# A change to a kernel

A Trainium2 kernel in Tile. Each change is traced through the code before it is run; then its result is given, and at the end why.

## The inputs

From the reference program:

~~~python
D_MODEL = 1024
BATCH = 1
SEQ = 512
DEPTH = 2
LRU_WIDTH = D_MODEL
LRU_BLOCKS = 8
LRU_BLOCK_W = LRU_WIDTH // LRU_BLOCKS
CONV_W = 4
LRU_C = 8.0
MLA_HEADS = 8
QK_NOPE = 128
QK_ROPE = 64
QK_HEAD = QK_NOPE + QK_ROPE
V_HEAD = D_MODEL // MLA_HEADS
Q_RANK = 256
KV_RANK = 128
ROPE_THETA = 10000.0
Q_BLOCK = 128
D_FF = -(-8 * D_MODEL // (3 * 256)) * 256
EPS = 1e-6
D_IN = LRU_WIDTH + Q_RANK + KV_RANK + QK_ROPE + 2 * D_MODEL
IN_SPLIT_POINTS = (LRU_WIDTH,
                   LRU_WIDTH + Q_RANK,
                   LRU_WIDTH + Q_RANK + KV_RANK,
                   LRU_WIDTH + Q_RANK + KV_RANK + QK_ROPE,
                   LRU_WIDTH + Q_RANK + KV_RANK + QK_ROPE + D_MODEL)
DEPTH_2 = 1
D_MIX = D_MODEL
MLSTM_WIDTH = D_MIX // 2
MLSTM_HEADS = 4
MLSTM_HEAD_DIM = MLSTM_WIDTH // MLSTM_HEADS
MLSTM_CHUNK = 64
CONV_WIDTH = 4
POOL_WIDTH = D_MIX - MLSTM_WIDTH
POOL_WINDOWS = (2, 4, 8, 16)
POOL_GROUPS = len(POOL_WINDOWS)
N_EXPERTS = 32
TOP_K = 4
def setup_inputs(seed=0):
    out = dict(first_inputs(seed))
    for name, value in second_inputs(seed + 1).items():
        if name != "x":
            out[name + "_2"] = value
    return out
def setup_inputs(seed=0):
    import zlib
    import numpy as np
    out = dict(_drawn_inputs(seed))
    spreads = {}
    factors = {'lru_ba': 8.0,
     'lru_bx': 4.388,
     'q_norm_g': 8.0,
     'kv_norm_g': 5.631,
     'ig_b_2': 64.0,
     'b_gate_2': 8.0,
     'b_up_2': 24.771,
     'b_down_2': 8.0,
     'head_norm_g_2': 2.855}
    for name, (base, spread) in spreads.items():
        noise = np.random.default_rng([zlib.crc32(name.encode()), seed]).standard_normal(out[name].shape)
        drawn = base * np.exp(spread * noise) if base else spread * noise
        out[name] = __import__('jax').numpy.asarray(drawn.astype(out[name].dtype))
    for name, factor in factors.items():
        out[name] = (out[name] * factor).astype(out[name].dtype)
    return out
~~~

## The kernel

This version passes the check below. Parts that the changes do not touch are left out, as marked.

~~~python
import numpy as _np
import concourse.bass as bass
import concourse.tile as tile
from concourse import mybir
from contextlib import ExitStack
F32 = mybir.dt.float32
F32R = mybir.dt.float32r
BF16 = mybir.dt.bfloat16
I32 = mybir.dt.int32
U32 = mybir.dt.uint32
AF = mybir.ActivationFunctionType
OP = mybir.AluOpType
# ... lines 13 to 15 left out
P = 128
T = 512
# ... lines 18 to 25 left out
HALF = (slice(0, T // 2), slice(T // 2, T))
# ... lines 27 to 35 left out
def _constants():
# ... lines 37 to 59 left out
    c[:, C_CAP:C_CAP + NE] = _np.array([sum(s) for s in SLOTS])[None, :]
    c[:, C_FEW:C_FEW + NE] = _np.array([sum(s) for s in FEW[0]])[None, :]
# ... lines 62 to 173 left out
class _Kernel:
# ... lines 175 to 196 left out
        self.nc.tensor.matmul(ps, l, r, start=first, stop=last)
# ... lines 198 to 201 left out
    def split(self, src, hi, lo):
        self.nc.scalar.activation(hi, src, AF.Copy)
        self.nc.vector.tensor_sub(lo, src, hi.bitcast(F32))
    def load(self, n):
        nc = self.nc
        while self.next < len(COLS) and len(self.ready) < n:
# ... lines 208 to 210 left out
            lo = self.st.tile([P, 1024], F32R, tag="wlo", name="wlo", bufs=3)
            raw = self.st.tile([P, 1024], F32, tag="raw", name="raw", bufs=self.nraw)
            nc.sync.dma_start(raw[:, :c], self.a["ws"][self.off[i]:self.off[i] + P * c].rearrange("(p c) -> p c", p=P))
            self.split(raw[:, :c], hi[:, :c], lo[:, :c])
            self.ready.append((hi, lo))
    def stream(self):
        self.load(3)
        if self.aside:
            self.aside.pop(0)()
        return self.ready.pop(0)
    def pair_steps(self, rhs, ps):
        ps += [self.acc(), self.acc()]
        n = len(rhs)
        for k0 in range(0, n, 4):
            hi, lo = self.stream()
            for k in range(k0, min(k0 + 4, n)):
                for m in range(2):
                    c = ((k - k0) * 2 + m) * P
                    self.lin(ps[m], (hi[:, c:c + P], lo[:, c:c + P]), rhs[k], k == 0, k == n - 1)
            yield
    def pair_mm(self, rhs):
        ps = []
        for _ in self.pair_steps(rhs, ps):
# ... lines 234 to 239 left out
    def pair_halves(self, rhs, after=None):
        n = len(rhs)
        w = self.take((n + 3) // 4)
        ps = [self.acc(), self.acc()]
        for z in range(2):
# ... lines 245 to 247 left out
            for k, r in enumerate(rhs):
                hi, lo = w[k // 4]
                for m in range(2):
                    c = (k % 4 * 2 + m) * P
                    self.lin(ps[m][:, s], (hi[:, c:c + P], lo[:, c:c + P]), (r[0][:, s], r[1][:, s]), k == 0, k == n - 1)
# ... lines 253 to 255 left out
    def rsqrt(self, src, n, eps, w):
        nc = self.nc
        v = self.sm(w, "rv%d" % w)
        nc.vector.tensor_scalar(v, src, 1.0 / n, eps, op0=OP.mult, op1=OP.add)
        return self.rsqrt_of(v, w)
    def rsqrt_of(self, v, w):
# ... lines 262 to 267 left out
        for _ in range(3):
# ... lines 269 to 282 left out
    def colsum(self, tiles, n=4):
        ps = self.aux()
# ... lines 285 to 289 left out
    def bcast(self, col, n=4, ps=None):
# ... lines 291 to 294 left out
        if ps is None:
# ... lines 296 to 298 left out
    def square_into(self, s, src, first, scale=1.0):
        nc = self.nc
        if first:
            nc.scalar.activation(s, src, AF.Square, scale=scale)
        else:
            q = self.tmp.tile([P, T], F32, tag="sq", name="sq", bufs=2)[:, :src.shape[1]]
            nc.scalar.activation(q, src, AF.Square, scale=scale)
# ... lines 306 to 430 left out
    def lead(self, h):
        nc, tc = self.nc, self.tc
        qs = self.aux()
        for k in range(KD):
            q = self.t()
            nc.scalar.activation(q, self.X[k], AF.Square)
            for j in range(4):
                w = slice(j * P, (j + 1) * P)
                self.mm(qs[:, w], q[:, w], self.ones, j == 0 and k == 0, j == 3 and k == KD - 1)
        rb = self.bcast(self.inv_rms(qs.rearrange("p (j q) -> p j q", j=4)[:, :, 0], 4))
        ps = [self.acc(), self.acc(), self.acc(), self.pts(), self.pts(), self.pts()]
        with tc.tile_pool(name="ada0", bufs=1, reuse_waits="tile", side="right") as pool:
            for k in range(KD):
# ... lines 444 to 450 left out
                self.norm_tile(0, 0, 1, k, rb, slice(0, T))
                for m in range(6):
                    hi, lo = w[m // 2]
                    c = (k % 4 * 2 + m % 2) * P
                    self.lin(ps[m], (hi[:, c:c + P], lo[:, c:c + P]), h[k], k == 0, k == KD - 1)
# ... lines 456 to 479 left out
    def pair(self, pool, shape, tag, bufs=1):
# ... lines 481 to 491 left out
    def mixer(self, l, h, ps):
        nc, tc = self.nc, self.tc
        with ExitStack() as c:
# ... lines 495 to 507 left out
            def norm_q(x):
                self.norm_small([r for r, _ in x], [q for _, q in x], 256,
# ... lines 510 to 526 left out
            def gated(c):
                for f in (2 * c, 2 * c + 1):
                    nc.vector.scalar_tensor_tensor(YA[f], sga.pop(f), 1.0, YA[f], op0=OP.add, op1=OP.mult)
# ... lines 530 to 540 left out
            def attend(f):
                po = self.attend(pa, heads[f // 2], f % 2, sc.pop(f))
                av[f] = self.t()
                nc.vector.scalar_tensor_tensor(av[f], sgb.pop(f), 1.0, po, op0=OP.add, op1=OP.mult)
# ... lines 545 to 550 left out
            steps = {"x": lru_in, "q": lambda n: norm_q([squares(p) for p in (self.pair_mm(h) if l else ps[4:])]),
# ... lines 552 to 554 left out
                     "y": lambda f: nc.gpsimd.tensor_add(YA[f], YA[f], av.pop(f))}
# ... lines 556 to 561 left out
            if l == 0:
                while self.aside:
                    self.aside.pop(0)()
# ... lines 565 to 580 left out
    def residual(self, m, ps, g, s=slice(0, T)):
        x = self.X[m][:, s]
        self.nc.vector.scalar_tensor_tensor(x, ps, g, x, op0=OP.mult, op1=OP.add)
    def square_x(self, m, s=slice(0, T)):
# ... lines 585 to 639 left out
    def proj_k(self, pool, hd, ckv):
        hd["w"] = wh, wl = self.stream()
        hd["k"] = []
        for i in range(2):
            ps = self.acc()
            c = slice(i * P, (i + 1) * P)
# ... lines 646 to 649 left out
    def proj_v(self, pool, hd, ckv):
        wh, wl = hd["w"]
        V = self.pair(pool, [P, 4, 256], "V")
        for jj in range(2):
            ps = self.acc()
            for j in range(2):
                s = slice((2 * jj + j) * P, (2 * jj + j + 1) * P)
# ... lines 657 to 661 left out
    def scores(self, pool, hd, i, kr):
        nc = self.nc
        pt = [self.pts() for _ in range(3)]
        nc.vector.memset(pt[2][:, 256:384], 0.0)
        for b in range(4):
            n = (b + 1) * P
            nn = max(n, 256)
            qs = slice(b * P, (b + 1) * P)
# ... lines 670 to 686 left out
    def attend(self, pool, hd, i, pt):
# ... lines 688 to 694 left out
        for j in range(4):
            src, o, n = ((0, 0, 512), (1, 0, 384), (2, 0, 256), (2, 256, 256))[j]
            v = slice(i * P, (i + 1) * P)
            self.lin(po[:, T - n:], (V[0][:, j, v], V[1][:, j, v]),
                     (pts[src][0][:, o:o + n], pts[src][1][:, o:o + n]), j == 0, j == 3)
        return po
    def ffn(self, l, h, pool, fill, done):
        nc = self.nc
        for half in range(2):
# ... lines 704 to 712 left out
            for m in range(0, KD, 2):
                if l == 0 and half and m == KD - 2:
                    self.last_pair(acts, 0, 40, (1, 0, 1))
                    break
# ... lines 717 to 830 left out
    def second_mixer(self):
        nc, tc = self.nc, self.tc
        h = list(zip(self.hh, self.hl))
        with ExitStack() as c:
# ... lines 835 to 843 left out
            for kk in range(0, KD, 2):
                hi, lo = self.stream()
# ... lines 846 to 850 left out
                for i in range(2):
                    for j in range(4):
                        s = slice(j * P, (j + 1) * P)
                        self.lin(ps[j], (h[kk + i][0][:, s], h[kk + i][1][:, s]),
                                 (hi[:, 512 * i:512 * i + 512], lo[:, 512 * i:512 * i + 512]),
# ... lines 856 to 950 left out
    def head_scores(self, pool, hd, q, k, M, E, sel):
# ... lines 952 to 958 left out
        for j in range(4):
            n = T - j * P
            nn = max(n, 256)
            s = slice(j * P, (j + 1) * P)
# ... lines 963 to 976 left out
    def head_sums(self, pool, hd, V, M, E, sel):
# ... lines 978 to 983 left out
        v = slice(n_ * P, (n_ + 1) * P)
# ... lines 985 to 1054 left out
    def split_rows(self, out, src):
        nc, g = self.nc, slice(NE, 2 * NE)
        nc.scalar.activation(out, src, AF.Copy)
        nc.vector.tensor_sub(out[g], src[g], out[g].bitcast(F32))
# ... lines 1059 to 1068 left out
    def router_tiles(self, m):
# ... lines 1070 to 1075 left out
        for k in (m, m + 1):
            f, g = slice(k * P, (k + 1) * P), slice((k - m) * P, (k - m + 1) * P)
# ... lines 1078 to 1083 left out
        f = slice(m * P, (m + 2) * P)
# ... lines 1085 to 1099 left out
        for j in range(4):
            nc.vector.scalar_tensor_tensor(lg[:, j], lp[:, NE * j:NE * j + NE], r[:, j:j + 1], self.rows[:, 8:8 + NE],
                                           op0=OP.mult, op1=OP.add)
            nc.vector.max(m8[:, j], lg[:, j])
            nc.vector.max_index(i8[:, j], m8[:, j], lg[:, j])
        ix = keep([P, 4, 4], "ix")
        nc.vector.tensor_copy(ix, i8[:, :, 0:4])
        for j in range(4):
            nc.scalar.activation(self.XN[:, j], self.XN[:, j], AF.Copy, scale=r[:, j:j + 1])
            nc.scalar.dma_start(self.H2[j * P:(j + 1) * P, :], self.XN[:, j])
        eq = rt.tile([P, 16, NE], F32, tag="XT", name="eq", bufs=2)
        nc.vector.tensor_tensor(eq, ix.rearrange("p j k -> p (j k)")[:, :, None].to_broadcast([P, 16, NE]),
                                e32[:, None, :].to_broadcast([P, 16, NE]), op=OP.is_equal)
        sel = keep([P, 4, NE], "sel")
        nc.vector.reduce_sum(sel, eq.rearrange("p (j k) e -> p j e k", k=4), axis=AX.X)
        selb = keep([P, 4, 3, NE], "selb", BF16)
        nc.vector.tensor_copy(selb, sel[:, :, None, :].to_broadcast([P, 4, 3, NE]))
        pp = self.pts()
        for j in range(4):
            for i in range(j + 1):
                self.mm(pp[:, NE * j:NE * j + NE], self.trib if i == j else self.onesb, selb[:, i, 0], j == 0, False)
        for j in range(4):
            self.mm(pp[:, 4 * NE:5 * NE], self.onesb, selb[:, j, 0], False, j == 3)
        pc = self.pts()
        for j in range(4):
            self.mm(pc[0:96, 0:1], selb[:, j].rearrange("p a e -> p (a e)"), self.onesb[:, 0:1], j == 0, j == 3)
        g4 = keep([P, 4, 4], "g4")
        nc.vector.tensor_sub(g4, m8[:, :, 0:4], m8[:, :, 0:1].to_broadcast([P, 4, 4]))
        nc.scalar.activation(g4, g4, AF.Exp)
        self.pos = hold([P, 4, NE], "pos")
        nc.vector.scalar_tensor_tensor(self.pos, pp[:, 0:4 * NE].rearrange("p (j e) -> p j e", j=4), 1.0, sel, op0=OP.add,
                                       op1=OP.mult)
        nc.vector.tensor_scalar(self.pos, self.pos, -1.0, None, op0=OP.add)
        self.cc = hold([96, 1], "cc")
        nc.vector.tensor_copy(self.cc, pc[0:96, 0:1])
        self.krow = hold([P, NE], "krow")
        nc.vector.scalar_tensor_tensor(self.krow, pp[:, 4 * NE:5 * NE], 32.0, cst[:, C_KEY:C_KEY + NE], op0=OP.mult,
                                       op1=OP.subtract)
        gs = keep([P, 4], "gs")
        nc.vector.reduce_sum(gs, g4, axis=AX.X)
        nc.vector.tensor_scalar(gs, gs, 1.702, None, op0=OP.mult)
        nc.vector.reciprocal(gs, gs)
        nc.vector.tensor_mul(g4, g4, gs[:, :, None].to_broadcast([P, 4, 4]))
        nc.vector.tensor_mul(eq, eq, g4.rearrange("p j k -> p (j k)")[:, :, None].to_broadcast([P, 16, NE]))
        self.G = hold([P, 4, 3, NE], "G")
        nc.vector.reduce_sum(self.G[:, :, 0], eq.rearrange("p (j k) e -> p j e k", k=4), axis=AX.X)
        nc.gpsimd.tensor_copy(self.G[:, :, 1:3], self.G[:, :, 0:1].to_broadcast([P, 4, 2, NE]))
        self.gate0 = hold([P, 4, 6], "gate0", BF16)
        self.parts(self.gate0[:, :, 0:3], self.G[:, :, 0, 0], keep([P, 4], "gr0"))
        nc.gpsimd.tensor_copy(self.gate0[:, :, 3:6], self.tok)
    def parts(self, out, src, tmp):
        nc = self.nc
        for i in range(3):
            z = out[i] if isinstance(out, list) else out[..., i]
            nc.vector.tensor_copy(z, tmp if i else src)
            if i < 2:
                nc.vector.tensor_sub(tmp, tmp if i else src, z)
    def rank(self, tp):
        nc, cst, rp, mo = self.nc, self.cst, self.rp, self.mo
        hold = lambda shape, name, dt=F32: rp.tile(shape, dt, name=name)
        keep = lambda shape, name, dt=F32: tp.tile(shape, dt, name=name)
        bank = lambda: self.ps2.tile([P, T], F32, tag="gu", name="gu", bufs=4)
        e32, p32 = cst[:, C_E32:C_E32 + NE], cst[:, C_P32:C_P32 + 1]
        t0 = bank()
        for j in range(4):
            nc.tensor.transpose(t0[0:NE, j * P:(j + 1) * P], self.pos[:, j], self.ident)
        pT = mo.tile([P, T], F32R, tag="g", name="pT", bufs=2)[0:NE]
        nc.scalar.activation(pT, t0[0:NE], AF.Copy)
        t1 = bank()
        for j in range(4):
            nc.tensor.transpose(t1[0:96, j * P:(j + 1) * P], self.G[:, j].rearrange("p a e -> p (a e)"), self.ident)
        self.gT = gT = mo.tile([P, T], F32R, tag="g", name="gT", bufs=2)[0:96]
        kc = keep([96, 1], "kc")
        nc.vector.scalar_tensor_tensor(kc, self.cc, 32.0, cst[0:96, C_KEYC:C_KEYC + 1], op0=OP.mult, op1=OP.subtract)
        cmp_ = keep([96, NE], "cmp")
        nc.vector.tensor_scalar(cmp_, self.krow[0:96], kc, None, op0=OP.is_gt)
        rk = keep([96, 1], "rk")
        nc.vector.reduce_sum(rk, cmp_, axis=AX.X)
        self.perm = hold([96, NE], "perm", F32R)
        nc.vector.tensor_scalar(self.perm, e32[0:96], rk, None, op0=OP.is_equal)
        pb = keep([NE, NE], "permb", BF16)
        nc.vector.tensor_copy(pb, self.perm[0:NE].bitcast(F32))
        t2 = bank()
        self.mm(t2[0:1, 0:NE], self.p32b[0:NE], pb, True, True)
        self.order = hold([1, NE], "order", I32)
        nc.vector.tensor_copy(self.order, t2[0:1, 0:NE])
        self.orderf = hold([1, NE], "orderf")
        nc.vector.tensor_copy(self.orderf, t2[0:1, 0:NE])
        self.split_rows(gT, t1[0:96])
        t3 = bank()
        for j in range(4):
            self.mm(t3[:, NE * j:NE * j + NE], pT[:, j * P:(j + 1) * P], self.perm[0:NE], j == 0, j == 3)
        self.posS = hold([P, 4, NE], "posS")
        nc.vector.tensor_copy(self.posS, t3[:, 0:4 * NE].rearrange("p (j e) -> p j e", j=4))
        self.posB = hold([P, 4, NE], "posB")
        nc.vector.tensor_scalar(self.posB, self.posS, -128.0, None, op0=OP.add)
        t4 = bank()
        for j in range(4):
            self.mm(t4[:, NE * j:NE * j + NE], gT[0:64, j * P:(j + 1) * P], self.perm[0:64], j == 0, j == 3)
        self.gates = hold([P, 4, NE, 6], "gates", BF16)
        nc.gpsimd.tensor_copy(self.gates[..., 3:6], self.tok[:, :, None, :].to_broadcast([P, 4, NE, 3]))
        self.parts(self.gates[..., 0:3], t4[:, 0:4 * NE].rearrange("p (j e) -> p j e", j=4),
                   mo.tile([P, 4, NE], F32, tag="bs", name="gr", bufs=4))
        cnt = mo.tile([NE, P], F32R, tag="bs", name="cnt", bufs=4)
        nc.gpsimd.tensor_copy(cnt, self.cc[0:NE].to_broadcast([NE, P]))
        t5 = bank()
        self.mm(t5[:, 0:NE], cnt, self.perm[0:NE], True, True)
        self.count = hold([P, NE], "count")
        nc.vector.tensor_copy(self.count, t5[:, 0:NE])
        over = keep([1, NE], "over")
        nc.vector.tensor_tensor(over, self.count[0:1], cst[0:1, C_FEW:C_FEW + NE], op=OP.is_gt)
        most = keep([1, 1], "most")
        nc.vector.reduce_max(most, over, axis=AX.X)
        self.many = hold([1, 1], "many", I32)
        nc.vector.tensor_copy(self.many, most)
    def down_bias_rows(self):
        nc, mo = self.nc, self.mo
        b = mo.tile([P, D], F32, tag="yy", name="bd", bufs=3)[0:96]
        for i in range(3):
            nc.scalar.dma_start(b[NE * i:NE * i + NE].rearrange("e (q c) -> e q c", q=4),
                                self.a["bias"][:, 2].rearrange("(e q) c -> e q c", q=4))
        self.bd = mo.tile([P, D], F32R, tag="yy", name="bdr", bufs=3)[0:96]
        nc.scalar.activation(self.bd, b, AF.Copy, scale=1.702)
        g = slice(2 * NE, 3 * NE)
        nc.vector.scalar_tensor_tensor(self.bd[g], b[g], 1.702, self.bd[g].bitcast(F32), op0=OP.mult, op1=OP.subtract)
    def down_bias(self, j):
        nc = self.nc
        y = self.mo.tile([P, D], F32, tag="yy", name="yb", bufs=3)
        for n in range(2):
            p, w = self.ps2.tile([P, T], F32, tag="dn", name="dn", bufs=2), slice(n * T, (n + 1) * T)
            self.mm(p, self.gT[:, j * P:(j + 1) * P], self.bd[:, w], True, True)
            nc.scalar.activation(y[:, w], p, AF.Copy)
        nc.gpsimd.dma_start(self.acc_d[j * P:(j + 1) * P, :], y, accum_op=OP.add)
    def overflow_list(self):
        nc, cst, rp, mo = self.nc, self.cst, self.rp, self.mo
        e32, cap = cst[:, C_E32:C_E32 + NE], cst[:, C_CAP:C_CAP + NE]
        sh = [P, 16, NE]
        w = [self.slot() for _ in range(3)]
        nb, end, beg, ex, oe, zero = (w[0][:, 64 * i:64 * i + NE] for i in range(6))
        nc.vector.tensor_sub(ex, self.count, cap)
        nc.vector.tensor_scalar(nb, ex, 0.5, None, op0=OP.is_gt)
        for c in (128.5, 256.5, 384.5):
            nc.vector.scalar_tensor_tensor(nb, ex, c, nb, op0=OP.is_gt, op1=OP.add)
        nc.vector.memset(zero, 0.0)
        nc.vector.tensor_tensor_scan(end, nb, zero, initial=0.0, op0=OP.add, op1=OP.add)
        nc.vector.tensor_sub(beg, end, nb)
        self.nover = rp.tile([1, 1], I32, name="nover")
        nc.vector.tensor_copy(self.nover, end[0:1, NE - 1:NE])
        m, q = (x.rearrange("p (i e) -> p i e", e=NE) for x in w[1:])
        it = e32[:, 0:16, None].to_broadcast(sh)
        row = lambda x: x[:, None, :].to_broadcast(sh)
        nc.vector.tensor_tensor(m, it, row(beg), op=OP.is_ge)
        nc.vector.tensor_tensor(q, it, row(end), op=OP.is_lt)
        nc.vector.tensor_mul(m, m, q)
        self.orank = rp.tile([P, 16], F32, name="orank")
        nc.vector.tensor_mul(q, m, row(e32))
        nc.vector.reduce_sum(self.orank, q, axis=AX.X)
        self.obase = rp.tile([P, 16], F32, name="obase")
        nc.vector.tensor_sub(q, it, row(beg))
        nc.vector.scalar_tensor_tensor(q, q, 128.0, row(cap), op0=OP.mult, op1=OP.add)
        nc.vector.tensor_mul(q, q, m)
        nc.vector.reduce_sum(self.obase, q, axis=AX.X)
        nc.vector.tensor_mul(q[0:1], m[0:1], self.orderf[:, None, :].to_broadcast([1, 16, NE]))
        nc.vector.reduce_sum(oe[0:1, 0:16], q[0:1], axis=AX.X)
        self.oexp = rp.tile([1, 16], I32, name="oexpi")
        nc.vector.tensor_copy(self.oexp, oe[0:1, 0:16])
    def overflow(self):
        nc, tc, mo = self.nc, self.tc, self.mo
        SP = mybir.EngineType.SP
        e32 = self.cst[:, C_E32:C_E32 + NE]
        n = nc.values_load(self.nover[0:1, 0:1], min_val=0, max_val=16)
        with tc.For_i(0, n, 1) as it:
            w = lambda shape, name, dt=F32: mo.tile(shape, dt, name=name, tag=name)
            rk, ba, ei = w([P, 1], "o_rk"), w([P, 1], "o_ba"), w([1, 1], "o_ei", I32)
            nc.vector.tensor_copy(rk, self.orank[:, bass.ds(it, 1)])
            nc.vector.tensor_copy(ba, self.obase[:, bass.ds(it, 1)])
            nc.vector.tensor_copy(ei, self.oexp[:, bass.ds(it, 1)])
            e = nc.values_load(ei[0:1, 0:1], engines=(SP,), min_val=0, max_val=NE - 1)
            m = w([P, NE], "o_m")
            nc.vector.tensor_scalar(m, e32, rk, None, op0=OP.is_equal)
            q = w([P, 4, NE], "o_q")
            mb = m[:, None, :].to_broadcast([P, 4, NE])
            nc.vector.tensor_mul(q, self.posS, mb)
            pos = w([P, 4], "o_pos")
            nc.vector.reduce_sum(pos, q, axis=AX.X)
            nc.vector.tensor_scalar(pos, pos, ba, None, op0=OP.subtract)
            g = w([P, 4, 6], "o_gate", BF16)
            nc.vector.tensor_copy(g[:, :, 3:6], self.tok)
            part = w([P, 4], "o_part")
            for i in range(3):
                nc.vector.tensor_mul(q, self.gates[:, :, :, i], mb)
# ... lines 1291 to 1296 left out
            bs = mo.tile([96, P], BF16, tag="bs", name="bs", bufs=4)
# ... lines 1298 to 1309 left out
            self.catch_up()
# ... lines 1311 to 1316 left out
                                    pos[:, :, None, None].to_broadcast([P, 4, 2, n]), op=OP.is_equal)
        else:
            b["oh"] = b["oh"][:, :, 0:n]
            nc.vector.tensor_tensor(b["oh"], cst[:, None, C_IO:C_IO + n].to_broadcast([P, 4, n]),
                                    pos[:, :, None].to_broadcast([P, 4, n]), op=OP.is_equal)
        return b
    def find(self, b, gate):
        nc, cst, mo = self.nc, self.cst, self.mo
        rows, n = b["n"], P if b["twin"] else b["n"]
        ip = self.tps()
        for j in range(4):
            self.mm(ip[0:n, 0:6], b["oh"][:, j], gate(j), j == 0, j == 3)
        s = self.sm(6, "ips")
        nc.scalar.activation(s[0:n], ip[0:n, 0:6], AF.Copy)
        q = self.sm(1, "iq")
        nc.vector.tensor_scalar(q[0:n], s[0:n, 5:6], cst[0:n, C_NPAD:C_NPAD + 1], cst[0:n, C_PAD:C_PAD + 1], op0=OP.mult,
                                op1=OP.add)
        b["idx"] = self.small.tile([P, 1], I32, tag="idx", name="idx", bufs=6)
        nc.vector.scalar_tensor_tensor(b["idx"][0:n], s[0:n, 3:4], s[0:n, 4:5], q[0:n], op0=OP.add, op1=OP.add)
        self.ng += 1
        b["x"] = x = self.xgs[:, self.ng % XG]
        nc.gpsimd.indirect_dma_start(out=x[0:rows], out_offset=None, in_=self.H2[:, :],
                                     in_offset=bass.IndirectOffsetOnAxis(ap=b["idx"][0:rows, 0:1], axis=0),
                                     bounds_check=T - 1, oob_is_err=False)
        b["g"] = self.small.tile([P, 1], F32, tag="gsl", name="gsl", bufs=6)
        nc.vector.scalar_tensor_tensor(b["g"][0:n], s[0:n, 0:1], s[0:n, 1:2], s[0:n, 2:3], op0=OP.add, op1=OP.add)
    def fetch(self, b):
        nc, mo, n = self.nc, self.mo, b["n"]
        turned = lambda tp, k, i: nc.tensor.transpose(tp[:, i * n:(i + 1) * n], b["x"][0:n, k * P:(k + 1) * P],
                                                      self.ident[0:n, 0:n])
        def small():
            tp = self.tps()
            for k in range(KD):
                turned(tp, k, k)
            if b["twin"]:
                b["xt"] = xt = mo.tile([P, KD, n], F32, tag="xf", name="xf", bufs=2)
                nc.scalar.activation(xt.rearrange("p k s -> p (k s)"), tp, AF.Copy)
            else:
                b["xt"] = xt = mo.tile([P, KD, P], F32R, tag="xn", name="xn", bufs=1)
                self.split(tp.rearrange("p (k s) -> p k s", k=KD), xt[:, :, 0:n], xt[:, :, n:P])
        def part(c):
            if c == 0:
                self.nx += 1
                b["xt"] = [x[:, self.nx % 2] for x in self.xts]
            tp = self.tps()
            for k in range(4):
                turned(tp, 4 * c + k, k)
            self.split(tp, *(x[:, 512 * c:512 * c + 512] for x in b["xt"]))
        return [small] if n == 64 else [lambda: part(0), lambda: part(1)]
    def rings(self, z):
        nraw, nw = (NRAW - RAW0, AHEAD + 1 - EARLY) if z else (RAW0, EARLY)
        self.raws += list(self.wp[z].tile([P, nraw, 2048], F32, name="raw").rearrange("p n c -> n p c"))
        self.ws += list(self.wp[z].tile([P, nw, 2, 1024], F32R, name="w").rearrange("p n h c -> n p h c"))
    def tps(self):
        return self.ps2.tile([P, T], F32, tag="tps", name="tps", bufs=2)
    def chunks(self, e, whole=False):
        return [[(self.wrow("wgu", e, 4 * n + c), whole) for c in range(4)] for n in range(2)] + [
            (self.wrow("wd", e, c), whole) for c in ((0, 2, 1, 3) if whole else range(4))]
    def queue(self, srcs):
# ... lines 1376 to 1386 stand in the diff
                nc.sync.dma_start(self.raw, src)
            raw = self.raw[:, 1024 * i:1024 * i + 1024]
            if whole:
                self.halves.append((raw, None))
                continue
            w = self.ws[self.nsplit % (AHEAD + 1)]
            self.nsplit += 1
# ... lines 1394 to 1401 stand in the diff
            self.later.pop(0)()
    def product(self, p, b, x, k, w, first, last):
        n, (hi, lo) = b["n"], w
        if n == 64:
            if first:
                self.mm(p, x[:, k], hi, True, False)
            self.mm(p[0:n], x[:, k, 0:n], lo, False, False)
            if not first:
                self.mm(p, x[:, k], hi, False, last)
        else:
            s = slice(k * P, (k + 1) * P)
            self.lin(p, (x[0][:, s], x[1][:, s]), (hi, lo), first, last)
    def gate_up(self, n, bsel, blocks, among=()):
        nc, mo = self.nc, self.mo
        among = list(among)
        if blocks[0]["twin"]:
            return self.gate_up_twin(n, bsel, blocks[0], among)
        ps = [[self.ps2.tile([P, T], F32, tag="gu", name="gu", bufs=4) for _ in range(2)] for _ in blocks]
        for c in range(4):
            for i in range(2):
                wt = self.weights()
                k = 2 * c + i
                for p, b in zip(ps, blocks):
                    for s in range(2):
                        w = slice(s * T, (s + 1) * T)
                        self.product(p[s], b, b["xt"], k, [x if x is None else x[:, w] for x in wt], k == 0, k == KD - 1)
                        if k == 0:
                            o = s * D + n * T
                            self.mm(p[s][0:b["n"]], bsel[:, 0:b["n"]], self.bias[:, o:o + T], False, False)
                self.step(among, k)
        for p, b in zip(ps, blocks):
            b["u%d" % n] = self.slot()[0:b["n"]]
            self.later += self.gated(p, b["n"], b["u%d" % n])
    def step(self, among, k):
        while among and (among[0][0] <= k or k == KD - 1):
            among.pop(0)[1]()
    def gate_up_twin(self, n, bsel, b, among):
        p = self.ps2.tile([P, T], F32, tag="gu", name="gu", bufs=4)
        for k in range(KD):
            w, _ = self.weights()
            for s in range(2):
                r = p[64 - 64 * s:128 - 64 * s]
                self.mm(r, b["xt"][:, k], w[:, s * T:(s + 1) * T], k == 0, k == KD - 1)
            if k == 0:
                for s in range(2):
                    o = s * D + n * T
                    self.mm(p[64 - 64 * s:128 - 64 * s], bsel[:, 0:64], self.bias[:, o:o + T], False, False)
            self.step(among, k)
        b["u%d" % n] = u = self.slot()[0:64]
        g = self.mo.tile([P, T], F32, tag="g", name="g", bufs=2)[0:64]
        nc = self.nc
        self.later += [lambda: nc.scalar.activation(g, p[64:P], AF.Silu, scale=1.702),
                       lambda: nc.vector.tensor_scalar(u, p[0:64], 8.0, -6.0, op0=OP.min, op1=OP.max),
                       lambda: nc.vector.scalar_tensor_tensor(u, g, SILU7, u, op0=OP.min, op1=OP.mult)]
    def gated(self, p, m, u):
        nc = self.nc
        g = self.mo.tile([P, T], F32, tag="g", name="g", bufs=2)[0:m]
        s = [g, u] if m < P else p
        def total(i):
            if m < P:
                nc.scalar.activation(s[i], p[i][m:P], AF.Copy)
                nc.vector.tensor_add(s[i], p[i][0:m], s[i])
        def up():
            total(1)
            nc.vector.tensor_scalar(u, s[1], 8.0, -6.0, op0=OP.min, op1=OP.max)
        return [lambda: total(0), lambda: nc.scalar.activation(g, s[0], AF.Silu, scale=1.702), up,
                lambda: nc.vector.scalar_tensor_tensor(u, g, SILU7, u, op0=OP.min, op1=OP.mult)][0 if m < P else 1:]
    def turn(self, blocks, n):
        nc, mo = self.nc, self.mo
        self.catch_up()
        for b in blocks:
            m, u = b["n"], b["u%d" % n]
            tp = self.tps()
            for k in range(4):
                nc.tensor.transpose(tp[:, k * m:(k + 1) * m], u[:, k * P:(k + 1) * P], self.ident[0:m, 0:m])
            if b["twin"]:
                h = mo.tile([P, 4, m], F32, tag="hf", name="hf", bufs=3)
                nc.scalar.activation(h.rearrange("p k s -> p (k s)"), tp[:, 0:256], AF.Copy)
            elif m == 64:
                h = mo.tile([P, T], F32R, tag="hTh", name="hn", bufs=4).rearrange("p (k s) -> p k s", k=4)
                self.split(tp[:, 0:256].rearrange("p (k s) -> p k s", k=4), h[:, :, 0:m], h[:, :, m:P])
            else:
                h = self.pair(mo, [P, T], "hT", bufs=4)
                self.split(tp, *h)
            b["h%d" % n] = h
    def down(self, n, blocks):
        nc, mo = self.nc, self.mo
        ps = [self.ps2.tile([P, T], F32, tag="dn", name="dn", bufs=2) for _ in blocks]
        for c in range(2):
            for i in range(2):
                wt = self.weights()
                for z in range(2):
                    k, w = 2 * i + z, slice(z * T, (z + 1) * T)
                    for p, b in zip(ps, blocks):
                        self.product(p, b, b["h%d" % c], k, [x[:, w] for x in wt], c == 0 and k == 0, c == 1 and k == 3)
        for p, b in zip(ps, blocks):
            if n == 0:
                b["y"] = mo.tile([P, D], F32, tag="yy", name="yy", bufs=3)
            self.later += self.scaled(p, b, n)
        if len(blocks) > 1:
            self.catch_up()
    def down_twin(self, b):
        nc = self.nc
        p = self.ps2.tile([P, T], F32, tag="dn", name="dn", bufs=2)
        rows = (p[0:64], p[64:P])
        for c in range(2):
            w = [self.weights()[0] for _ in range(4)]
            for k in range(4):
                x = slice(k % 2 * T, k % 2 * T + T)
                for z in range(2):
                    self.mm(rows[z], b["h%d" % c][:, k], w[2 * z + k // 2][:, x], c == 0 and k == 0, c == 1 and k == 3)
        b["y"] = y = self.mo.tile([P, D], F32, tag="yy", name="yy", bufs=3)
        def scale(z):
            nc.scalar.activation(y[0:64, z * T:(z + 1) * T], rows[z], AF.Copy, scale=b["g"][64 * z:64 * z + 64])
        self.later += [lambda: scale(0), lambda: scale(1), lambda: self.scatter(b)]
    def scatter(self, b):
        m = b["n"]
        self.nc.gpsimd.indirect_dma_start(out=self.acc_d[:, :],
                                          out_offset=bass.IndirectOffsetOnAxis(ap=b["idx"][0:m, 0:1], axis=0),
                                          in_=b["y"][0:m], in_offset=None, compute_op=OP.add)
    def scaled(self, p, b, n):
        nc, m = self.nc, b["n"]
        y = b["y"][0:m, n * T:(n + 1) * T]
        def low():
            nc.scalar.activation(y, p[m:P], AF.Copy)
        def scale():
            if m == P:
                nc.scalar.activation(y, p, AF.Copy, scale=b["g"])
            else:
                nc.vector.tensor_add(y, p[0:m], y)
                nc.scalar.activation(y, y, AF.Copy, scale=b["g"][0:m])
        return ([low] if m < P else []) + [scale] + ([lambda: self.scatter(b)] if n else [])
    def wrow(self, name, e, c):
        return self.a[name][bass.ds(e, 1), c].rearrange("a p c -> p (a c)")
    def first_weights(self):
        self.todo, self.halves, self.later, self.nsplit, self.nload = [], [], [], 0, 0
        self.raws, self.ws = [], []
        self.rings(0)
        self.chosen = [self.chunks(0)]
        self.queue(self.chosen[0][0] + self.chosen[0][1])
        self.split_ahead(EARLY)
    def experts(self):
        nc, mo = self.nc, self.mo
        self.rings(1)
        self.us, self.nu, self.nx = mo.tile([P, 4, T], F32, name="u"), 0, 0
        self.xts = self.pair(mo, [P, 2, D], "xt")
        self.xgs, self.ng = mo.tile([P, XG, D], F32, name="xg"), 0
        nc.gpsimd.memset(self.xgs, 0.0)
        b = self.block(self.pos[:, :, 0], P)
        self.find(b, lambda j: self.gate0[:, j])
        self.split_ahead(AHEAD + 1)
        self.down_bias_rows()
        with self.tc.tile_pool(name="rank", bufs=1, reuse_waits="tile") as tp:
            self.rank(tp)
        for j in range(4):
            self.down_bias(j)
        for f in self.fetch(b):
            f()
        cur = self.selector(NE - 1), [b]
        self.gate_up(0, *cur)
        self.catch_up()
        many = nc.values_load(self.many[0:1, 0:1], min_val=0, max_val=1)
        state = lambda: (list(self.todo), list(self.halves), self.nsplit, self.nload, self.raw, self.nu, self.nx, self.ng)
        kept, first = state(), dict(b)
        with self.tc.If(many == 0) as fits:
            self.ranked(cur, *FEW)
        with fits.Else():
            self.todo, self.halves, self.nsplit, self.nload, self.raw, self.nu, self.nx, self.ng = kept
            b.clear()
            b.update(first)
            self.ranked(cur, SLOTS, RANKS, True)
            self.overflow()
    def selector(self, r):
        bs = self.mo.tile([96, P], BF16, tag="bs", name="bs", bufs=4)
        self.nc.gpsimd.tensor_copy(bs, self.perm[:, r:r + 1].bitcast(F32).to_broadcast([96, P]))
        return bs
    def ranked(self, cur, slots, ranks, more=False):
        nc, mo = self.nc, self.mo
        SP = mybir.EngineType.SP
        order = list(self.chosen)
        def blocks_of(r):
            return [self.block(p[:, :, r], n, slots[r] == (64,)) for p, n in zip((self.posS, self.posB), slots[r])]
        def start(r, blocks):
            for b in blocks:
                self.find(b, lambda j: self.gates[:, j, r])
            e = nc.values_load(self.order[0:1, r:r + 1], engines=(SP,), min_val=0, max_val=NE - 1)
            order.append(self.chunks(e, slots[r] == (64,)))
            return self.selector(r), blocks
        def down(blocks):
            if blocks[0]["twin"]:
                return self.down_twin(blocks[0])
            for n in range(2):
                self.down(n, blocks)
        def tiles(blocks, us):
            c = sum(0.9 if b["twin"] else 1.4 if b["n"] == P else 0.95 for b in blocks)
            return max(0, min(KD - 1, int(us / c)))
# ... lines 1598 to 1604 stand in the diff
            for f in self.fetch(nxt[1][0]):
                f()
            for i in range(1, NE):
                prev, cur = cur, nxt
                self.queue(order[i - 1][2:] + order[i][1])
                among = [(tiles(cur[1], 4), lambda: self.turn(prev[1], 1))]
                if i + 1 < NE:
                    r = ranks[i]
                    found, got = blocks_of(r), []
                    among.insert(0, (tiles(cur[1], 2), lambda: got.append(start(r, found))))
                self.gate_up(0, *cur, among)
                if i + 1 < NE:
                    nxt = got[0]
                    self.queue(order[i + 1][0])
                else:
                    self.queue(order[i][2:])
                if i == 1 and more:
                    self.overflow_list()
                down(prev[1])
                self.gate_up(1, *cur, [(0, lambda: self.turn(cur[1], 0))] +
                             (fetches(cur[1], nxt[1], 4) if i + 1 < NE else []))
            self.catch_up()
            self.turn(cur[1], 1)
            down(cur[1])
            self.catch_up()
    def finish_start(self):
        self.nf = self.mo.tile([P, D], F32, tag="xn", name="nf", bufs=1)
        self.nc.scalar.dma_start(self.nf, self.a["nfrow"].to_broadcast([P, D]))
    def finish(self):
        nc, mo = self.nc, self.mo
        xs = []
        for j in range(4):
            if j % 2 == 0:
                w = self.raws[j // 2]
            x = w[:, D * (j % 2):D * (j % 2) + D]
            (nc.scalar if j % 2 else nc.sync).dma_start(x, self.acc_d[j * P:(j + 1) * P, :])
            xs.append(x)
        for j, x in enumerate(xs):
            q = mo.tile([P, D], F32, tag="yy", name="yy", bufs=3)
            s = self.sm(1, "fs")
            if j % 2:
                nc.vector.scalar_tensor_tensor(q, x, 1.0, x, op0=OP.mult, op1=OP.mult, accum_out=s)
            else:
                nc.scalar.activation(q, x, AF.Square, accum_out=s)
            r = self.inv_rms(s, 1, 1e-5)
            nc.vector.scalar_tensor_tensor(x, x, r, self.nf, op0=OP.mult, op1=OP.mult)
# ... lines 1651 to 1656 stand in the diff
EARLY = 2
CU = 1
CV = 6
SGB = 2
AHEAD = 3
SLOTS = [(128, 128)] * 2 + [(128, 64)] * 5 + [(128,)] * 9 + [(64,)] * 15 + [(128,)]
RANKS = [16, 17, 0, 18, 7, 19, 1, 20, 21, 8, 22, 2, 9, 23, 3, 24, 25, 4, 26, 27, 5, 28, 10, 11, 29, 6, 30, 12, 13, 14, 15]
FEW = ([(128, 128)] * 2 + [(128, 64)] * 3 + [(128,)] * 6 + [(64,)] * 20 + [(128,)],
       [11, 0, 12, 13, 5, 14, 2, 15, 16, 6, 17, 18, 1, 19, 20, 7, 21, 22, 3, 23, 24, 8, 25, 26, 4, 27, 28, 9, 29, 10, 30])
def _build(tc, a, out):
    with ExitStack() as ctx:
        k = _Kernel(ctx, tc, a, out)
        k.dram = ctx.enter_context(tc.tile_pool(name="dram", bufs=1, space=DRAM))
        routed, router = ExitStack(), ExitStack()
        pool = lambda n, **kw: tc.tile_pool(name=n, bufs=1, reuse_waits="tile", **kw)
        with pool("psum", space=PSUM) as k.psum:
            with ExitStack() as dense:
                k.main = dense.enter_context(pool("main"))
                k.tmp = dense.enter_context(pool("tmp"))
                k.st = dense.enter_context(pool("stream"))
                k.right = ExitStack()
                with pool("tables") as k.tab:
                    k.setup()
                    k.first_block()
                with k.right:
                    y = k.second_mixer()
                k.rp = routed.enter_context(pool("routed", side="right"))
                k.wp = [routed.enter_context(pool("weights0", side="right"))]
                k.first_weights()
                k.router_start(router.enter_context(pool("router", side="right")), k.rp)
                k.out_mixer(y, k.router_tiles)
            k.route(k.rp)
            router.close()
        k.mo = ctx.enter_context(pool("moe"))
        k.wp.append(ctx.enter_context(pool("weights1")))
        k.ps2 = ctx.enter_context(pool("psum2", space=PSUM))
        k.experts()
        k.finish_start()
        k.finish()
        routed.close()
def kernel(**inputs):
    import concourse.bacc as _bacc
    from concourse.bass_utils import run_bass_kernel_spmd as _run
    nc = _bacc.Bacc("TRN2", target_bir_lowering=False, num_devices=1)
    laid = _layout(inputs)
    arrays, a = {}, {}
    for name, v in laid.items():
        arrays["in_" + name] = v
        a[name] = nc.dram_tensor("in_" + name, v.shape, mybir.dt.from_np(v.dtype), kind="ExternalInput").ap()
    out = nc.dram_tensor("out_0_dram", (1, T, D), F32, kind="ExternalOutput").ap()
    with tile.TileContext(nc) as tc:
        _build(tc, a, out)
    r = _run(nc, [arrays], core_ids=[0])
    return r.results[0]["out_0_dram"]
~~~

## The check

Each version is built for the chip and then run in the instruction-level simulator with its race detector on. The run must end, and the outputs must be finite and agree with the reference within bounds. A version can fail by a data race, a semaphore race, a deadlock, NaN or inf, wrong values, a read of memory that it has not written, or a refusal by the build. The simulator fills memory that was never written with NaN and refuses most reads of bytes that still belong to an earlier tile. Tile gives a tile its slot at its first write; tiles of one tag take their slots in the order in which the code first writes them, while other ready work may be reordered; a deadlock over slots is found when the kernel is built.

## Change 1, to the kernel above

~~~diff
--- before.py
+++ after.py
@@ -1376,11 +1376,8 @@
         self.todo += [(s, i, w) for s, w in srcs for i in range(2)]
     def split_ahead(self, n):
         nc = self.nc
-        while self.todo and len(self.halves) < 2 * NRAW - 6:
-            src, i, whole = self.todo[0]
-            if not whole and sum(lo is not None for _, lo in self.halves) >= n:
-                break
-            self.todo.pop(0)
+        while self.todo and len(self.halves) < n:
+            src, i, whole = self.todo.pop(0)
             if i == 0:
                 self.raw = self.raws[self.nload % NRAW]
                 self.nload += 1
@@ -1394,8 +1391,8 @@
             self.split(raw, w[:, 0], w[:, 1])
             self.halves.append((w[:, 0], w[:, 1]))
     def weights(self):
+        self.catch_up(CU + len(self.later) // CV)
         self.split_ahead(AHEAD + 1)
-        self.catch_up(CU + len(self.later) // CV)
         return self.halves.pop(0)
     def catch_up(self, n=None):
         for _ in range(len(self.later) if n is None else min(n, len(self.later))):
@@ -1598,7 +1595,7 @@
         def fetches(cur, nxt, us):
             k = tiles(cur, us)
             return [(k + i, f) for i, f in enumerate([f for b in nxt for f in self.fetch(b)])]
-        with self.tc.manual_schedule(engines={mybir.EngineType.PE}):
+        with self.tc.manual_schedule(engines=IN_ORDER):
             nxt = start(ranks[0], blocks_of(ranks[0]))
             self.queue(order[1][0])
             self.gate_up(1, *cur, [(0, lambda: self.turn(cur[1], 0))])
@@ -1651,6 +1648,7 @@
             (nc.scalar if j % 2 else nc.sync).dma_start(self.out[0, j * P:(j + 1) * P, :], x)
 SILU7 = 11.914 / (1.0 + _np.exp(-11.914))
 ASIDE = (3, 1)
+IN_ORDER = {mybir.EngineType.PE, mybir.EngineType.Activation, mybir.EngineType.DVE}
 NRAW = 9
 RAW0 = 5
 XG = 2
~~~

### Trace

1. The hunks, in order.
 - `split_ahead`: the loop now runs `while self.todo and len(self.halves) < n`, so whole (twin) weights lose their deeper prefetch. It touches the `raws` ring (9), the `ws` ring (4), SP DMAs and the ACT/DVE splits.
 - `weights`: `catch_up` moves ahead of `split_ahead`. It touches the order of deferred ACT/DVE work.
 - `ranked`: `manual_schedule` covers `IN_ORDER` instead of PE alone.
 - New constant `IN_ORDER`: PE, Activation, DVE.

2. Rings: can the new `split_ahead` overwrite live weights? `first_weights` calls with n=2: one raw load and splits 0 and 1, inside the five raws and two ws present. After `rings(1)`, n=4 fills ws 0..3. In the middle, one half is popped, its matmuls are emitted, and the next call splits into that slot, so writes follow readers in program order. `down_twin` takes four halves before using any: at most 4 queued plus 4 held, about five raws of nine. This closes.

3. State across `If`/`Else`: `halves`, `todo`, `nsplit`, `nload` and `raw` are restored, and `self.catch_up()` runs before the branch, so `later` is empty. Closed.

4. `weights` order: `catch_up(CU + len(self.later) // CV)` pops 1 entry for a `later` of 3, and 2 for 6. Order among the deferred entries is still FIFO, and `h`, `u` and `y` consumers are guarded by `turn`'s full `catch_up()` or come later in the FIFO. Values do not change.

5. In-order ACT and DVE: is there a place where program order itself waits on a later instruction? Slots are the candidate: "gu" has 4, "tps" 2, "dn" 2, all 8 PSUM banks. PE was in program order before; ACT and DVE were free to move ready work forward.

6. Order of experts in the `FEW` branch: the first cur is rank 31 (128,), then ranks 11, 0, 12, ... Rank 11 is (64,), a twin; rank 0 is (128, 128); rank 12 is a twin. At i=1 cur is rank 11, and `gate_up(1, *cur, ...)` runs `gate_up_twin`. Its `turn(cur[1], 0)` at k=0 empties `later`; at its end three entries are appended: ACT Silu reading `p[64:P]`, DVE `tensor_scalar(u, p[0:64], 8.0, -6.0, ...)`, and DVE multiply. Nothing between there and i=2's `gate_up` pops them.

7. i=2, cur is rank 0. `ps` has two tiles for each of two blocks: four "gu" tiles. One of the four slots is still held by the twin's p. At k=0 `weights()` pops 1 + 3 // 6 = 1 entry: the Silu only. The matmuls then write A p[0], A p[1], B p[0] into three slots. B p[1] needs the twin's bank, whose DVE read of `p[0:64]` has not yet been emitted. PE stops there, in order.

8. Does that DVE read come next? The next weights call would pop it ahead of its split. But `self.step(among, k)` runs first, still at k=0. The first entry is `(tiles(cur[1], 2), start)`: c = 1.4 + 1.4 = 2.8, int(2 / 2.8) = 0, so `among[0][0] <= k` holds. `start` calls `find` for rank 12.

9. `find` emits in order:
 - PE: `self.mm(ip[0:n, 0:6], b["oh"][:, j], gate(j), ...)`, behind the blocked B p[1] matmul.
 - ACT: `nc.scalar.activation(s[0:n], ip[0:n, 0:6], AF.Copy)`, which needs that PE result.
 - DVE: `nc.vector.tensor_scalar(q[0:n], s[0:n, 5:6], ...)`, which needs s.

 The twin's `tensor_scalar(u, p[0:64], ...)` is emitted only by the k=1 weights call, after q on DVE. The printed `find`, `start` and `selector` hold no `catch_up`.

10. The circle: DVE q waits for ACT s; s waits for PE ip; ip stands behind B p[1]; B p[1] waits for the twin's bank; that bank waits for the DVE read queued behind q. With PE alone in order, DVE could take the twin's read early, since its input was ready. Now it cannot. The Trainium skill's PSUM page gives eight banks per partition, and all eight are spoken for, so no spare bank breaks it.

11. Other places: a single 128 block before a pair (rank 7 before 21 is not such; `RANKS` has 7 before 19) would leave a similar late p[1] reader. Pairs never stand side by side in either list, so a fuller clash is absent. The `Else` list has 17 (a twin) followed by rank 0, which repeats the same circle. Lines of `block` are partly left out; its visible work is DVE, issued before `gate_up`, and does not alter the circle.

12. Weighing: the ring and state changes close. The slot cycle in step 10 follows from printed code on every schedule that keeps the three engines in program order, and is found at build before any value is computed. The remaining doubt is what `manual_schedule` does exactly. The forecast is a deadlock.

Verdict before the run: it deadlocks (chance of passing: 10 in 100).

### Result

The version deadlocked.

~~~text
DeadlockException: Deadlock detected!
Tile bs_14536 (needed by I-14537, InstTensorCopy from kernel.py::1573) is waiting for a slot of tag 'bs' (without tag= or offset=, a tile's tag is its name) of pool 'moe' (bufs=4); all of that tag's slots are held by bs_13454, bs_13723, bs_13943, bs_14282.
Tile gu_13897 (needed by I-13913, InstMatmult from kernel.py::197) is waiting for a slot of tag 'gu' (without tag= or offset=, a tile's tag is its name) of pool 'psum2' (bufs=4); all of that tag's slots are held by gu_13823, gu_13894, gu_13895, gu_13896.
If the tiles on a line above must be live at the same time, raise bufs= for their tag or give some of them another tag.
  line 1705, in kernel: with tile.TileContext(nc) as tc:
~~~

## Trying a fix

Steps 7 to 10 hold. gu_13823 is the twin's bank, gu_13894 to gu_13896 the pair's first three, and I-13913 writes gu_13897. bs_14536 is a later selector copy, likely held up behind that stop. Pairs need `later` emptied before their first matmul.

~~~diff
--- before.py
+++ after.py
@@ -1414,4 +1414,6 @@
         if blocks[0]["twin"]:
             return self.gate_up_twin(n, bsel, blocks[0], among)
+        if len(blocks) > 1:
+            self.catch_up()
         ps = [[self.ps2.tile([P, T], F32, tag="gu", name="gu", bufs=4) for _ in range(2)] for _ in blocks]
         for c in range(4):
~~~

Every pair now finds all four "gu" readers emitted before its first matmul, in both rank lists. After a pair, one block needs at most two banks, and the first weights call pops the Silu and `up` that free them. "dn" is emptied by `turn` or by the pair's own drain. FIFO order stays, so values should hold. The doubt is the "bs" line, if it is a separate hold, and allocation in the left-out `block` lines. Chance of passing: 80 in 100.

The patched version passed the check.

The pass shows that the circle is gone and that the "bs" line was no separate fault; values held in the simulator, and the patched version was not run on a chip. The patch cures the fault in both rank lists. "Pairs need `later` emptied" asks too much: only the entries that read "gu" tiles must come out, and for this circle it is enough that they do so before the DVE work of `find`. The full drain gives up spreading the rest over a pair's `weights` calls. All four of the change's hunks stay.

## Why change 1 failed

The rule, from the message: a "gu" tile waits until one of the tag's four slots is released, so with the engines in program order that slot's last read must be written before anything on its own queue that depends on the waiting matmul. In the kernel before the change only PE was in order, so DVE could take the twin's read early. The "bs" line was a consequence: a slot still held for the `Else` branch, likely that of `selector(NE - 1)`, lies beside three of experts at or behind the stop.

On a chip. The build stops while the instructions are being ordered, so no program exists and nothing reaches a chip.

The trace in hindsight. The forecast was right. Steps 7 to 10 decided it and hold: three of four "gu" slots filled beside the twin's, one deferred entry popped, and `find` queued on DVE ahead of the twin's read. Recounted: 1 + 3 // 6 = 1, int(2 / 2.8) = 0, and 4 + 2 + 2 = 8 banks. The rank orders in steps 6 and 11 hold too. Steps 6 and 11 leaned on `block`, partly left out: a `catch_up` in it would have emitted the twin's read. The message, with gu_13823 still held, bears them out. The result bears on step 12's doubt: the deadlock is what PE and DVE kept in program order give; the circle does not need ACT's order, so the result does not test it. The trace did not foresee the "bs" line. Step 11's repeat in the `Else` list is the same fault; the patched version drains `later` before that pair as well.

To carry over. When a Tile change puts more engines under `manual_schedule`, check each deferred PSUM read for being written after the matmul that needs its slot, and after an operation on its own queue that depends on that matmul or on work behind it in its queue. Count slots as the tiles still unread plus all that the next stage opens.
